# A change to a kernel

A Trainium2 kernel in raw Bass. Each change is traced through the code before it is run; then its result is given, and at the end why.

## The inputs

From the reference program:

~~~python
D_MODEL = 1024
BATCH = 1
SEQ = 512
DEPTH = 2
N_EVEN = (DEPTH + 1) // 2
N_ODD = DEPTH // 2
EPS = 1e-6
ROPE_THETA = 10000.0
BLOCK = 128
A_HEADS = 8
A_KV_HEADS = 2
A_GROUP = A_HEADS // A_KV_HEADS
A_HEAD_DIM = D_MODEL // 16
A_WINDOW = 128
A_WIDTH = A_HEADS * A_HEAD_DIM
A_KV_WIDTH = A_KV_HEADS * A_HEAD_DIM
B_WIDTH = D_MODEL // 2
POOL_WINDOWS = (2, 4, 8, 16)
B_GROUPS = len(POOL_WINDOWS)
B_GROUP_DIM = B_WIDTH // B_GROUPS
EVEN_IN = A_WIDTH + 2 * A_KV_WIDTH + B_WIDTH
C_HEADS = 8
C_NOPE = 64
C_ROPE = 32
C_VDIM = 64
C_Q_RANK = D_MODEL // 4
C_KV_RANK = D_MODEL // 8
C_WIDTH = C_HEADS * C_VDIM
D_WIDTH = D_MODEL // 2
D_BLOCKS = 8
D_BLOCK_DIM = D_WIDTH // D_BLOCKS
CONV_WIDTH = 4
LRU_C = 8.0
ODD_IN = C_Q_RANK + C_KV_RANK + C_ROPE + 2 * D_WIDTH
D_FF = 4 * D_MODEL
F32 = jnp.float32
DEPTH_2 = 1
PLE_DIM = 256
D_MIX = D_MODEL
HEAD_DIM = 64
RMS_EPS = 1e-6
CONV_W = D_MIX // 4
CONV_K = 3
NSA_HEADS = 6
NSA_KV_HEADS = 2
NSA_GROUP = NSA_HEADS // NSA_KV_HEADS
def setup_inputs(seed=0):
    out = dict(first_inputs(seed))
    for name, value in second_inputs(seed + 1).items():
        if name != "x":
            out[name + "_2"] = value
    return out
def setup_inputs(seed=0):
    import zlib
    import numpy as np
    out = dict(_drawn_inputs(seed))
    spreads = {}
    factors = {'e_norm_mix': 4.451,
     'e_sink': 8.0,
     'e_pool_scale': 4.474,
     'o_norm_mix': 3.407,
     'o_g_cq': 8.0,
     'o_g_ckv': 8.0,
     'o_conv_b': 10.306,
     'o_lru_ba': 64.0,
     'o_lru_bx': 64.0,
     'final_norm': 7.958,
     'conv_b_2': 28.294,
     'norm_mlp': 6.632,
     'norm_mix_2': 5.162,
     'cmp_pe_2': 23.27,
     'p_2': 8.0,
     'w_ple_gate_2': 8.0,
     'w_ple_proj_2': 8.0}
    for name, (base, spread) in spreads.items():
        noise = np.random.default_rng([zlib.crc32(name.encode()), seed]).standard_normal(out[name].shape)
        drawn = base * np.exp(spread * noise) if base else spread * noise
        out[name] = __import__('jax').numpy.asarray(drawn.astype(out[name].dtype))
    for name, factor in factors.items():
        out[name] = (out[name] * factor).astype(out[name].dtype)
    return out
~~~

## The kernel

This version passes the check below. Parts that the changes do not touch are left out, as marked.

~~~python
from contextlib import ExitStack
import concourse.bass as bass
import numpy as np
from concourse import mybir
F32 = mybir.dt.float32
F32R = mybir.dt.float32r
ALU = mybir.AluOpType
ACT = mybir.ActivationFunctionType
AX = mybir.AxisListType.X
P = 128
SEQ = 512
D = 1024
KT = D // P
TT = SEQ // P
FF = 4 * D
SUBS = 8
RING = 4
# ... lines 18 to 21 left out
MLA_HEADS, NOPE, ROPE = 8, 64, 32
NSA_R, HD = 3, 64
# ... lines 24 to 34 left out
LRU_UNITS = [0, 4, 1, 5, 2, 6, 3, 7]
# ... lines 36 to 38 left out
TILE0, SUB0, NTILES = {}, {}, {}
_t = _s = 0
for _name, _n, _k in STAGES:
    TILE0[_name], SUB0[_name], NTILES[_name] = _t, _s, _n
# ... lines 43 to 65 left out
BLOCK_END = block_ends()
# ... lines 67 to 76 left out
NORMS = [("even", 8), ("mlp0", 8), ("odd", 8), ("cq", 2), ("ckv", 1), ("mlp1", 8), ("final", 16),
         ("mix2", 0), ("out", 8)]
NORM, SQ0, NORM_TILES = {}, {}, dict(NORMS)
_t = 0
for _i, (_name, _n) in enumerate(NORMS):
    NORM[_name], SQ0[_name] = _i, _t
# ... lines 83 to 109 left out
def program(nc, x_t, stream, params, consts, ropes, invcnt, p_t, out_t):
    with ExitStack() as ctx:
        def sb(name, shape, dt=F32):
            return ctx.enter_context(nc.sbuf_tensor(name, shape, dt))
        def sem(name):
            return ctx.enter_context(nc.semaphore(name))
# ... lines 116 to 120 left out
        x = sb("x", [P, KT, SEQ])
        raw = sb("raw", [P, RING, D])
# ... lines 123 to 127 left out
        rms = sb("rms", [P, 3, SEQ])
# ... lines 129 to 134 left out
        gates = sb("gates", [P, TT * 32])
        small = sb("small", [P, 16, 8])
        std = sb("std", [P, len(NORMS), TT])
        rtok = sb("rtok", [P, len(NORMS), TT])
# ... lines 139 to 142 left out
        bank = [ctx.enter_context(nc.psum_tensor(f"bank{i}", [P, SEQ], F32)) for i in range(8)]
        raw_in = [sem(f"raw_in{i}") for i in range(RING)]
        hi_made, lo_made, block_used = sem("hi_made"), sem("lo_made"), sem("block_used")
        acc_full, z_ready = sem("acc_full"), sem("z_ready")
        split_hi, split_lo = sem("split_hi"), sem("split_lo")
        sq_ready, sq_used, sums_full = sem("sq_ready"), sem("sq_used"), sem("sums_full")
        std_ready, rtok_ready, rms_full, rms_ready = sem("std_ready"), sem("rtok_ready"), sem("rms_full"), sem("rms_ready")
# ... lines 150 to 155 stand in the diff
        o_out = sem("o_out")
        relu_made, mlp_hi, mlp_lo = sem("relu_made"), sem("mlp_hi"), sem("mlp_lo")
        src_ready = sem("src_ready")
        key_rope = sem("key_rope")
        decay_made, beta_sq, beta_made, gelu_made = (sem(s) for s in ("decay_made", "beta_sq", "beta_made", "gelu_made"))
        lam_act, sp_made = sem("lam_act"), sem("sp_made")
        silu_made, hid_in, hid_sig, hid_made, cmp_full, cmp_ready = (sem(s) for s in ("silu_made", "hid_in", "hid_sig", "hid_made", "cmp_full", "cmp_ready"))
        gates_turned, gates_ready = sem("gates_turned"), sem("gates_ready")
        log_den, lse_ready, lse_full, lse_exp = sem("log_den"), sem("lse_ready"), sem("lse_full"), sem("lse_exp")
        ls_max, ple_sig = sem("ls_max"), sem("ple_sig")
        vstep, y_ready, stored = sem("vstep"), sem("y_ready"), sem("stored")
# ... lines 167 to 169 left out
        def g(name, i=0, n=1):
            return par[:, PCOL[name][0] + i:PCOL[name][0] + i + n]
        ident = c("ident")
        def square_sum(name, m=0):
            return rms[:, 1 if name == "cq" or name == "final" and m % 2 == 0 else 2, :]
# ... lines 175 to 178 left out
        z0, z1, z2 = Z(0), Z(1), Z(2)
# ... lines 180 to 195 left out
        mla_k = [z1(i) for i in (12, 13, 16, 17, 20, 21, 24, 25)]
        mla_v = [z1(28), z1(29), arena[:, 7, :], arena[:, 15, :]]
        def decay_tmp(u):
            return z1(4 + u) if u < 4 else tmp[:, u - 4, :]
        def gate(kind, u):
            return 8 * (u // 4) + 4 * kind + u % 4
        def gate_tile(kind, u):
            return z1(12 + gate(kind, u))
# ... lines 204 to 211 left out
        def unit(u, family):
# ... lines 213 to 227 left out
            if "r" in u:
                qt, br = u["qt"], u["branch"]
                n = N_CMP if br == 0 else P * (qt + 1)
                col = 32 * qt + 9 * u["g"] + 3 * u["r"] + br
                return dict(q=z2(8 + u["r"])[b, P * qt:P * (qt + 1)], n=n,
                            k=cmpk[b, 0:N_CMP] if br == 0 else z2(11 + 2 * br)[b, 0:n],
                            mask=c("cmpmask", 32 * qt, 32 * qt + N_CMP) if br == 0 else c("causal", 640 - n, 640),
                            scale=HD ** -0.5, sink=None,
                            v=[cmpv[0:N_CMP, b]] if br == 0 else
                              [z2(12 + 2 * br)[:, P * t + b.start:P * t + b.stop] for t in range(qt + 1)],
                            out=(b.start, P * qt), gate=gates[:, col:col + 1], first=br == 0, last=br == 2)
# ... lines 239 to 241 left out
            return dict(q=z2(21 + gi)[b, P * t:P * (t + 1)], k=z2(24 + gi)[b, P * lo:P * (t + 1)], n=P * (t + 1 - lo),
                        mask=mask, scale=HD ** -0.5, sink=None,
# ... lines 244 to 251 left out
        NORM_LAG, TURN_LAG, VALUE_LAG = 2, 3, 4
        SCORE_BANKS = {"even": (2, 3, 6), "mla": (2, 3, 6), "last": (2, 3, 6, 7)}
        def probs(i, n):
            return more[:, i % 4 - 2, 0:n] if i % 4 >= 2 else tmp[:, 2 + i % 4, 0:n]
        def groups_after(family, step):
            n = max(u["group"] for u in FAMILY[family]) + 1
            return [k for k in range(n) if last_of(family, k) + VALUE_LAG + 1 == step]
# ... lines 259 to 266 stand in the diff
                    sp.dma_start(raw[:, j, :], stream[RING * i + j]).then_inc(raw_in[j], 16)
            for m in range(KT):
                sp.wait_ge(y_ready, m + 1)
                sp.dma_start(out_t[P * m:P * (m + 1), :], arena[:, m, :]).then_inc(stored, 16)
            sp.wait_ge(stored, 16 * KT)
        @block.gpsimd
        def _(pool):
            with pool.Fori(0, NBLOCKS // RING) as i:
                for j in range(RING):
                    pool.wait_ge(hi_made, RING * i + (j + 1))
                    pool.tensor_tensor(w_lo[:, j, :], raw[:, j, :], w_hi[:, j, :].bitcast(F32),
                                       ALU.subtract).then_inc(lo_made, 1)
        @block.tensor
        def _(pe):
# ... lines 281 to 291 left out
            def head(stage, op, norm, after_down=False):
                t0, b0 = TILE0[stage], SUB0[stage] // SUBS
                for k in range(KT):
                    need_split(op, k)
                    for i in range(HEAD):
# ... lines 297 to 301 left out
                        if k == KT - 1:
                            mm.then_inc(acc_full, 1)
# ... lines 304 to 306 left out
            def linear(name, operand, n=SEQ, subs=None, after=None, headed=0):
# ... lines 308 to 312 left out
                for i in range(headed, ntiles):
# ... lines 314 to 324 left out
                    mm.then_inc(acc_full, 1)
# ... lines 326 to 332 left out
            def norm_sums(name):
                pe.wait_ge(sq_used, SQ0[name] + NORM_TILES[name])
                kinds = 2 if name == "final" else 1
                for col in range(TT * kinds):
                    t = col % TT
                    mm = pe.matmul(bank[2 if name == "ckv" else 0][:, col:col + 1],
                                   square_sum(name, col // TT)[:, P * t:P * (t + 1)], c("ones"),
                                   start=col == 0, stop=col == TT * kinds - 1, skip_group_check=True)
                mm.then_inc(sums_full, 1)
            def norm_spread(name):
                pe.wait_ge(rtok_ready, NORM[name] + 1)
                if name == "mix2":
                    pe.wait_ge(rms_ready, NORM[name])
                for t in range(TT):
                    mm = pe.matmul(bank[3 if name == "ckv" else 1][:, P * t:P * (t + 1)], rtok[:, NORM[name], t:t + 1].broadcast_to([P, P]), ident,
# ... lines 348 to 350 left out
            def rotate(n, tile, ready, rot, m, b):
                pe.wait_ge(z_ready, ready)
                if b == 7:
                    pe.wait_ge(roped, n)
                elif n >= 2:
                    pe.wait_ge(roped, n - 1)
                pe.matmul(bank[b][0:m, :], rot[0:m, 0:m], tile[0:m, :], start=True, stop=True).then_inc(rot_full, 1)
            def turn_values(tiles):
                for tile, ready in tiles:
                    pe.wait_ge(z_ready, ready)
                    if turn_count[0] >= 2:
                        pe.wait_ge(v_tok, turn_count[0] - 1)
                    for t in range(TT):
                        mm = pe.transpose(bank[turn_count[0] % 2][:, P * t:P * (t + 1)], tile[:, P * t:P * (t + 1)], ident)
                    mm.then_inc(turned, 1)
                    turn_count[0] += 1
            def attention(family, beside=lambda step: None):
                units, u0 = FAMILY[family], UNIT0[family]
# ... lines 369 to 375 stand in the diff
                        if step >= len(score_banks):
                            pe.wait_ge(masked, gu + 1 - len(score_banks))
                        pe.matmul(bank[score_banks[step % len(score_banks)]][:, 0:u["n"]], u["q"], u["k"], start=True, stop=True).then_inc(s_full, 1)
                    i = step - TURN_LAG - more_ahead
                    if 0 <= i < n:
                        u, gu = units[i], u0 + i
                        pe.wait_ge(p_ready, gu + 1)
                        if i >= 2:
                            pe.wait_ge(pt_ready, gu - 1)
                        for a in range(0, u["n"], P):
# ... lines 386 to 392 stand in the diff
                        grp = GROUP0[family] + u["group"]
                        if u["group"] >= 2 and units[i - 1]["group"] != u["group"]:
                            if family == "last":
                                pe.wait_ge(o_out, u["group"] - 1)
                            else:
                                pe.wait_ge(split_lo, SPLIT0["eattn" if family == "even" else "mattn"] + u["group"] - 1)
                        at, col = u["out"]
                        for b, v in enumerate(u["v"]):
                            kw = v.shape[0]
                            mm = pe.matmul(bank[grp % 2][at:at + 64, col:col + P], v,
# ... lines 403 to 406 left out
            def mlp(layer):
                op, arena0 = f"mlp{layer}", 16 * ((layer + 1) % 2)
                t0, b0 = TILE0[f"up{layer}"], SUB0[f"up{layer}"] // SUBS
                def up(i, j):
# ... lines 411 to 413 left out
                    for k in range(KT):
                        mm = product(bank[4 + (t0 + j) % 4][:, :], (b0 + j) % RING, k, *splits[op, k], k == 0, k == KT - 1)
                    mm.then_inc(acc_full, 1)
# ... lines 417 to 425 left out
                def down(i, j, first, last):
                    pe.wait_ge(lo_made, RING * i + (b1 + j + 1))
                    pe.wait_ge(mlp_lo, RING * i + (layer * FF // P + j + 1))
                    for m in (4, 5, 6, 7, 0, 1, 2, 3) if first else range(KT):
# ... lines 430 to 432 left out
                        if last:
                            mm.then_inc(acc_full, 1)
# ... lines 435 to 458 left out
            def beside_even(step):
                if step in (1, 9):
                    rotate_even(3 + step // 8)
                if step % 8 == 0 and step < len(EVEN):
                    pe.wait_ge(roped, 2 + step // 8)
            pe.wait_ge(v_tok, 1)
# ... lines 465 to 476 left out
            linear("oin_c", split_operand("odd"), after=lambda i: norm_sums("cq") if i == 2 else None)
            norm_sums("ckv")
            def spread_ranks(i):
                if i == 2:
                    norm_spread("cq")
                    norm_spread("ckv")
                    rotate(5, z1(3), TILE0["oin_c"] + 4, c("rot_mla"), 96, 2)
            linear("uq", split_operand("cq"), after=spread_ranks)
            for h in range(2):
                rotate(6 + h, mla_q[h], TILE0["uq"] + h + 1, c("rot_mla"), 96, 3 - h)
            linear("ukn", split_operand("ckv"))
            linear("uv", split_operand("ckv"))
            turn_values([(mla_v[i], TILE0["uv"] + i + 1) for i in range(4)])
            pe.wait_ge(v_tok, 5)
            pe.wait_ge(z_ready, TILE0["oout"])
            def beside_mla(step):
                h = step // 4 + 2
                if step % 4 == 1 and h < MLA_HEADS:
                    rotate(6 + h, mla_q[h], TILE0["uq"] + h + 1, c("rot_mla"), 96, 7)
                if step % 4 == 0 and step // 4 < MLA_HEADS:
                    pe.wait_ge(roped, 7 + step // 4)
                    pe.wait_ge(key_rope, step // 4 + 1)
            attention("mla", beside_mla)
            linear("oout", lambda i, k: (need_split("lru" if k >= 4 else "mattn", k % 4),
                                         splits["lru" if k >= 4 else "mattn", k % 4])[1])
            mlp(1)
            head("zin", "mix2", "final", after_down=True)
            norm_spread("final")
            norm_spread("mix2")
            def at_zin(n):
                if n == 8:
                    pe.wait_ge(silu_made, 1)
                    for t in range(TT):
# ... lines 510 to 512 left out
                if 11 <= n < 16:
                    pe.wait_ge(gates_ready, 1)
                    i = (14, 16, 27, 28, 29)[n - 11]
                    turn_values([(z2(i), TILE0["zin"] + ZIN.index(i) + 1)])
# ... lines 517 to 541 left out
            pe.wait_ge(v_tok, 10)
# ... lines 543 to 548 left out
            def out2_head(i, ks):
# ... lines 550 to 554 left out
                if ks[-1] == KT - 1:
                    mm.then_inc(acc_full, 1)
# ... lines 557 to 582 left out
        def _(act):
            prepared = [0]
            def prepare(n):
                while prepared[0] <= min(n, NBLOCKS - 1):
                    b = prepared[0]
                    act.wait_ge(raw_in[b % RING], 16 * (b // RING + 1))
                    if b >= RING:
                        what, count = BLOCK_END[b - RING]
                        act.wait_ge(acc_full if what == "tile" else block_used, count)
                    nc.scalar.activation(w_hi[:, b % RING, :], raw[:, b % RING, :], ACT.Copy).then_inc(hi_made, 1)
                    prepared[0] += 1
            def prepare_stage(name):
                i = [s[0] for s in STAGES].index(name)
                end = SUB0[STAGES[i + 1][0]] if i + 1 < len(STAGES) else NBLOCKS * SUBS
                prepare(end // SUBS - 1 + RING - 1)
            def hi_of(name, i, src, scale=1.0):
                nc.scalar.activation(splits[name, i][0], src, ACT.Copy, scale=scale).then_inc(split_hi, 1)
            def square(name, m, src, scale=1.0):
# ... lines 601 to 603 left out
                nc.scalar.activation(tmp[:, 4 + q % 2, :], src, ACT.Square, scale=scale).then_inc(sq_ready, 1)
            def root(name, n):
                nc.scalar.activation(unread[:, NORM[name]:NORM[name] + 1], c("ones"), ACT.Sqrt)
                order = [n for n, _ in NORMS if n != "mix2"]
                act.wait_ge(sums_full, order.index(name) + 1)
                nc.scalar.activation(std[:, NORM[name], :], bank[2 if name == "ckv" else 0][:, 0:TT], ACT.Sqrt, bias=c("eps"),
                                     scale=1.0 / n).then_inc(std_ready, 1)
            def norm(name, gain, ready, next_stage, stage=None):
                for m in range(KT):
# ... lines 613 to 621 stand in the diff
                return lambda m: act.wait_ge(z_ready, TILE0[stage] + m + 1)
            def attention(family, evacuate, beside=lambda step: None):
                units, u0 = FAMILY[family], UNIT0[family]
                n = len(units)
                for step in range(n + VALUE_LAG + 1):
                    beside(step)
                    if step < n:
# ... lines 629 to 635 left out
                        nc.scalar.activation(probs(step, w), tmp[:, step % 2, 0:w], ACT.Exp,
                                             bias=negm[:, step:step + 1], scale=-1.0,
                                             accum_out=den[:, step:step + 1]).then_inc(exp_done, 1)
                    i = step - TURN_LAG
                    if 0 <= i < n:
# ... lines 641 to 645 left out
                        nc.scalar.activation(tmp[0:m, 4 + i % 2, 0:w], bank[4 + i % 2][0:m, 0:w],
                                             ACT.Copy).then_inc(pt_ready, 1)
# ... lines 648 to 651 left out
            def mlp(layer):
# ... lines 653 to 655 left out
                def ahead(i, j, base, first=False):
                    b = base + j + RING - 1
                    act.wait_ge(raw_in[b % RING], 16 * i + 16 * (b // RING + 1))
                    if base == b0 or first:
                        act.wait_ge(acc_full, RING * i + (TILE0[f"up{layer}"] + base - b0 + j))
                    else:
                        act.wait_ge(block_used, RING * i + (used0 + j))
                    nc.scalar.activation(w_hi[:, b % RING, :], raw[:, b % RING, :], ACT.Copy).then_inc(hi_made, 1)
                def up(i, j, prepared_ahead=False):
# ... lines 665 to 667 left out
                    act.wait_ge(acc_full, t + 1)
# ... lines 669 to 677 left out
                for k in range(2):
                    act.wait_ge(z_ready, t0 + k + 1)
                    nc.scalar.activation(mlp_op[:, 0, k, :], src[:, SEQ * k:SEQ * (k + 1)], ACT.Copy).then_inc(mlp_hi, 1)
                for j in range(RING):
                    up(FF // P // RING - 1, j)
                def down(i, j):
                    ahead(i, j, b1)
                    act.wait_ge(z_ready, t1)
                    nc.scalar.activation(mlp_op[:, 0, (j + 1) % 2, :], src[:, bass.ds(SEQ * RING * i + SEQ * (j + 1), SEQ)],
                                         ACT.Copy).then_inc(mlp_hi, 1)
# ... lines 688 to 695 left out
                for j in range(RING):
                    if j < RING - 1:
                        down(FF // P // RING - 1, j)
                    else:
# ... lines 700 to 712 stand in the diff
                    act.dma_start(arena[:, 29:33, :], invcnt).then_inc(inv_in, 16)
                if m == KT - 1:
                    act.wait_ge(con_in, 16)
            norm("even", "g_even", arrived, "ein")
            nc.scalar.activation(small[:, 0, :], g("lam", 0, 8), ACT.Abs).then_inc(lam_act, 1)
            act.wait_ge(lam_act, 1)
            nc.scalar.activation(small[:, 1, :], small[:, 0, :], ACT.Exp, scale=-1.0).then_inc(lam_act, 1)
            for i in range(4):
                prepare(HEAD + RING - 1 + max(i - 1, 0))
                act.wait_ge(src_ready, i + 1)
                hi_of("pool", i, z0(14 + i))
            prepare_stage("ein")
            prepare_stage("pool")
            for i in range(4):
                act.wait_ge(z_ready, TILE0["pool"] + i + 1)
                hi_of("pooled", i, z0(10 + i))
            def even_out(k):
                if k == 0:
                    act.wait_ge(acc_full, TILE0["pool"] + 4)
                group_done("even", k)
                hi_of("eattn", k, bank[(GROUP0["even"] + k) % 2][:, :])
# ... lines 734 to 740 left out
            def xc_hi(part):
                for i in (2 * part, 2 * part + 1):
                    act.wait_ge(src_ready, 4 + i + 1)
                    if part:
                        act.wait_ge(acc_full, TILE0["oin_b"])
                    hi_of("xc", i, z1(28 + i))
            def gates_of(part):
                t0 = TILE0["lru_b" if part else "lru_a"]
                act.wait_ge(z_ready, t0)
                for i in range(2 * half):
                    act.wait_ge(acc_full, t0 + i + 1)
# ... lines 752 to 754 left out
            def decays_of(part):
                for i in range(half):
                    u = LRU_UNITS[half * part + i]
                    act.wait_ge(z_ready, TILE0["lru_b" if part else "lru_a"] + 2 * half)
                    nc.scalar.activation(decay_tmp(u), gate_tile(0, u), ACT.Exp,
                                         scale=small[:, 14, u:u + 1]).then_inc(decay_made, 1)
                    nc.scalar.activation(gate_tile(0, u), gate_tile(0, u), ACT.Tanh,
                                         scale=small[:, 15, u:u + 1]).then_inc(decay_made, 1)
                    if i == 1:
                        prepare(b + (14 if part else 11))
            def betas_of(part):
                for i in range(half * part, half * (part + 1)):
                    act.wait_ge(beta_sq, i + 1)
                    u = LRU_UNITS[i]
                    nc.scalar.activation(gate_tile(0, u), gate_tile(0, u), ACT.Sqrt, scale=-1.0).then_inc(beta_made, 1)
# ... lines 770 to 782 left out
            for m in range(2):
                act.wait_ge(z_ready, TILE0["oin_c"] + m + 1)
                square("cq", m, z1(m))
                hi_of("cq", m, z1(m), g("g_cq", m))
                prepare(b + 15 + m)
# ... lines 788 to 820 stand in the diff
                group_done("mla", k)
                hi_of("mattn", k, bank[(GROUP0["mla"] + k) % 2][:, :])
            attention("mla", mla_out, beside_mla)
            norm("mlp1", "g_mlp1", rows("oout"), "up1", "oout")
            mlp(1)
# ... lines 826 to 834 stand in the diff
            nc.scalar.activation(std[:, NORM["mix2"], :], small[:, 11, 0:TT], ACT.Sqrt, bias=c("eps"),
                                 scale=1.0 / D).then_inc(std_ready, 1)
            block0 = SUB0["zin"] // SUBS
            for n in range(33):
                prepare(block0 + n + min(max(n - 6, 0), 8) + RING - 1)
                if n == 3:
                    for i in range(4):
                        act.wait_ge(src_ready, 14 + i + 1)
                        hi_of("cmp", i, tmp[:, i, :])
                if n == 7:
                    act.wait_ge(z_ready, TILE0["zin"] + ZIN.index(17) + 1)
# ... lines 846 to 850 left out
                for i in {20: (6, 7), 26: (18, 19, 20, 30, 31, 32)}.get(n, ()):
                    act.wait_ge(z_ready, TILE0["zin"] + ZIN.index(i) + 1)
                    nc.scalar.activation(z2(i), z2(i), ACT.Silu).then_inc(silu_made, 1)
            for i in range(2):
                act.wait_ge(src_ready, 18 + i + 1)
                act.wait_ge(acc_full, TILE0["zin"] + 33)
                hi_of("conv2", i, z2(4 + i))
            def last_out(k):
                if k < NSA_R:
                    act.wait_ge(o_out, k + 1)
                    hi_of("nsa", k, z2(18 + k))
# ... lines 862 to 870 left out
            nc.scalar.activation(tmp[:, 5, :], tmp[:, 5, :], ACT.Exp, scale=-1.0).then_inc(lse_exp, 1)
# ... lines 872 to 876 left out
            for k in range(2):
                nc.scalar.activation(mlp_op[:, 0, k, :], arena[:, 24 + k, :], ACT.Copy).then_inc(mlp_hi, 1)
# ... lines 879 to 890 left out
        def _(dve):
            steps = [0]
            def mark(ins):
                ins.then_inc(vstep, 1)
                steps[0] += 1
                return steps[0]
            def step(ins):
                dve.wait_ge(vstep, mark(ins))
            TTn, TS, STT = nc.vector.tensor_tensor, nc.vector.tensor_scalar, nc.vector.scalar_tensor_tensor
            def lo_of(name, i, src, scale=None):
                e = SPLIT0[name] + i
                dve.wait_ge(split_hi, e + 1)
                hi, lo = splits[name, i]
                if scale is None:
                    return TTn(lo, src, hi.bitcast(F32), ALU.subtract).then_inc(split_lo, 1)
                return STT(lo, src, scale, hi.bitcast(F32), ALU.mult, ALU.subtract).then_inc(split_lo, 1)
            def spread(name, slot=0, then=None, gain=None):
                k = NORM[name]
                dve.wait_ge(std_ready, k + 1)
                if gain is None:
                    nc.vector.reciprocal(rtok[:, k, :], std[:, k, :]).then_inc(rtok_ready, 1)
                else:
                    step(nc.vector.reciprocal(small[:, 9, 0:TT], std[:, k, :]))
                    TTn(rtok[:, k, :], small[:, 9, 0:TT], gain, ALU.mult).then_inc(rtok_ready, 1)
# ... lines 915 to 918 left out
                nc.vector.tensor_copy(rms[:, slot, :], bank[3 if name == "ckv" else 1][:, :]).then_inc(rms_ready, 1)
                dve.wait_ge(rms_ready, k + 1)
            def add_square(name, m):
# ... lines 922 to 926 left out
                else:
                    dve.wait_ge(sq_used, q)
                    TTn(total, total, new, ALU.add).then_inc(sq_used, 1)
            def norm(name, gain, ready=None, taken_from=None):
                ahead = 2 if taken_from and taken_from.startswith("down") else 0
                for step_ in range(KT + ahead):
                    if taken_from and step_ < KT:
                        residual_tile(taken_from, step_)
                    m = step_ - ahead
                    if m < 0:
                        continue
# ... lines 938 to 949 stand in the diff
                t = TILE0[name] + i
                dve.wait_ge(acc_full, t + 1)
                return bank[4 + t % 4]
            def scaled(name, i, out, slot=0, m=P):
                src = taken(name, i)
                TTn(out[0:m, :], src[0:m, :], rms[0:m, slot, :], ALU.mult).then_inc(z_ready, 1)
            def residual_tile(name, m):
# ... lines 957 to 959 left out
                TTn(x[:, m, :], src[:, :], x[:, m, :], ALU.add).then_inc(z_ready, 1)
            def rotate(n, tile, m, b, scratch):
                dve.wait_ge(rot_full, n + 1)
                if n:
                    dve.wait_ge(roped, n)
# ... lines 965 to 967 left out
                TTn(tile[0:m, :], one, two, ALU.add).then_inc(roped, 1)
            values = [0]
            def turn_values(tiles):
                for tile in tiles:
                    values[0] += 1
                    dve.wait_ge(turned, values[0])
                    nc.vector.tensor_copy(tile, bank[(values[0] - 1) % 2][:, :]).then_inc(v_tok, 1)
            def attention(family, evacuate, beside=lambda step: None):
                units, u0 = FAMILY[family], UNIT0[family]
                n = len(units)
                for s in range(n + VALUE_LAG + 1):
# ... lines 979 to 983 left out
                    if s < n:
# ... lines 985 to 987 left out
                        if u["sink"] is not None:
                            col = small[:, 13, u["sink"]:u["sink"] + 1]
                            nc.vector.tensor_copy(tmp[:, s % 2, u["n"]:u["n"] + 1], col).then_inc(sink_put, 1)
                        dve.wait_ge(s_full, gu + 1)
                        nc.vector.tensor_tensor_reduce(
                            tmp[:, s % 2, 0:u["n"]], bank[SCORE_BANKS[family][s % len(SCORE_BANKS[family])]][:, 0:u["n"]], u["mask"], -u["scale"],
                            3e38 if u["sink"] is None else col, ALU.add, ALU.min, negm[:, s:s + 1]).then_inc(masked, 1)
# ... lines 995 to 1007 left out
            def mlp(layer):
# ... lines 1009 to 1013 left out
                def up(i, j):
                    dve.wait_ge(relu_made, RING * i + (layer * FF // P + j + 1))
                    TTn(tmp[:, j % 2, :], tmp[:, j % 2, :], rms[:, 1, :], ALU.mult).then_inc(vstep, 1)
# ... lines 1017 to 1036 left out
            def cut_conv(out, src, taps, w, bias, done=None):
# ... lines 1038 to 1040 left out
                for i in others:
                    a, b = max(0, -taps[i]), SEQ - max(0, taps[i])
                    ins = STT(out[:, a:b], src[:, a + taps[i]:b + taps[i]], w(i), out[:, a:b], ALU.mult, ALU.add)
                    if done is not None and i == others[-1]:
                        ins.then_inc(done, 1)
                    else:
                        step(ins)
            def log_decay():
# ... lines 1049 to 1061 left out
                TS(small[:, 14, :], small[:, 9, :], -LRU_C, None, ALU.mult).then_inc(sp_made, 1)
                TS(small[:, 15, :], small[:, 9, :], -LRU_C / 2, None, ALU.mult).then_inc(sp_made, 1)
            dve.wait_ge(par_in, 16)
            TS(small[:, 13, :], g("sink", 0, 8), -1.0, None, ALU.mult)
            norm("even", "g_even", lambda m: dve.wait_ge(x_in[m], 16))
            log_decay()
            wide = [tmp[:, 2 * i:2 * i + 2, :].rearrange("p a b -> p (a b)") for i in range(2)]
            def pool(grp):
                u = z0(6 + grp)
                dve.wait_ge(z_ready, TILE0["ein"] + EIN.index(6 + grp) + 1)
# ... lines 1072 to 1107 left out
            def beside_even(step):
                if step in (2, 10):
                    rotate_even(3 + step // 8)
                if step in (3, 4, 5, 6):
                    lo_of("pooled", step - 3, z0(10 + step - 3))
            def even_out(k):
                src = group_bank("even", k)
                lo_of("eattn", k, src[:, :])
# ... lines 1116 to 1120 left out
            def conv(j):
                dve.wait_ge(z_ready, TILE0["oin"] + j + 1)
                cut_conv(z1(28 + j), z1(4 + j), (-2, -1, 0, 1), lambda i: g("conv_w", 4 * i + j), g("conv_b", j),
                         src_ready)
            def lru_decay(pos):
                u = LRU_UNITS[pos]
                dve.wait_ge(decay_made, 2 * pos + 2)
# ... lines 1128 to 1133 stand in the diff
                step(TTn(ig, ig, z1(28 + u % 4), ALU.mult))
# ... lines 1135 to 1145 stand in the diff
            for j in range(2):
                scaled("oin", j, z1(OIN[j]))
                conv(j)
            scaled("oin", 2, z1(OIN[2]))
            for j in range(2):
                lo_of("xc", j, z1(28 + j))
            scaled("oin", 3, z1(OIN[3]))
            conv(2)
            scaled("oin", 4, z1(OIN[4]))
            conv(3)
            scaled("oin", 5, z1(OIN[5]))
            for j in range(2, 4):
                lo_of("xc", j, z1(28 + j))
            dve.wait_ge(z_ready, TILE0["oin_b"])
            for i in range(2):
                scaled("oin_b", i, z1(OIN[6 + i]))
                lru_decay(2 * i)
                lru_decay(2 * i + 1)
            dve.wait_ge(z_ready, TILE0["oin_c"])
            for i in range(2):
                lru_scan(2 * i)
                lru_scan(2 * i + 1)
                scaled("oin_c", i, z1(OIN[8 + i]))
                lru_sum(i)
            lru_decay(4)
            lru_decay(5)
            for m in range(2):
                add_square("cq", m)
                lo_of("cq", m, z1(m), g("g_cq", m))
            scaled("oin_c", 2, z1(OIN[10]))
            lru_decay(6)
# ... lines 1177 to 1206 stand in the diff
            attention("mla", mla_out, beside_mla)
            TTn(small[:, 12, :], g("g_final", 0, 8), g("g_mix2", 0, 8), ALU.mult).then_inc(src_ready, 1)
            values[0] += 4
            norm("mlp1", "g_mlp1", taken_from="oout")
            mlp(1)
            def second_norm():
                first = rtok[:, NORM["final"], :]
                step(TTn(small[:, 11, 4:8], first, first, ALU.mult))
                TTn(small[:, 11, 0:TT], small[:, 11, 4:8], bank[0][:, TT:2 * TT], ALU.mult).then_inc(src_ready, 1)
            norm("final", small[:, 12, :], taken_from="down1")
            spread("final", 1, then=second_norm)
            spread("mix2", gain=rtok[:, NORM["final"], :])
            def code_positions():
                for i in range(4):
# ... lines 1221 to 1225 left out
                    TTn(tmp[:, i, 0:CMP_STRIDE * n].rearrange("p (n i) -> p n i", i=CMP_STRIDE),
                        z2(11 + kv)[:, CMP_STRIDE * half:].rearrange("p (n i) -> p n i", i=CMP_STRIDE),
                        code.broadcast_to([P, n, CMP_STRIDE]), ALU.add).then_inc(src_ready, 1)
                for i in range(4):
                    lo_of("cmp", i, tmp[:, i, :])
# ... lines 1231 to 1234 left out
            for n, i in enumerate(ZIN):
# ... lines 1236 to 1238 left out
                if 21 <= i < 30 and gi:
                    src = taken("zin", n)
                    r = DILATIONS[gi]
                    TTn(residues(z2(i), r), dilate(src[:, :], r), dilate(rms[:, 0, :], r), ALU.mult).then_inc(z_ready, 1)
# ... lines 1243 to 1256 left out
                if n == 15:
                    for kv in range(2):
                        dve.wait_ge(block_used, BLOCK_END[SUB0[f"cmp{4 * kv + 3}"] // SUBS][1])
                        step(nc.vector.tensor_copy(hid[:, kv, :], bank[2 + kv][:, 0:32]))
                        TTn(hid[:, kv, :], hid[:, kv, :], bank[2 + kv][:, 32:64], ALU.add).then_inc(hid_in, 1)
# ... lines 1262 to 1305 left out
            TTn(tmp[:, 4, :], tmp[:, 4, :], z2(26), ALU.add).then_inc(ls_max, 1)
# ... lines 1307 to 1320 left out
            for m in range(KT):
# ... lines 1322 to 1326 left out
                TTn(x[:, m, :], x[:, m, :], tmp[:, 2, :], ALU.add).then_inc(z_ready, 1)
# ... lines 1328 to 1332 left out
            nc.vector.reciprocal(rtok[:, k, :], std[:, k, :]).then_inc(rtok_ready, 1)
            dve.wait_ge(rms_full, k + 1)
            for m in range(KT):
                STT(arena[:, m, :], x[:, m, :], g("g_out", m), bank[1][:, :], ALU.mult, ALU.mult).then_inc(y_ready, 1)
# ... lines 1337 to 1359 left out
def weight_stream(a):
# ... lines 1361 to 1374 left out
    lru = np.zeros((2, 2, 4, P, P), gates.dtype)
    lru[:, :, :, :64, :64] = gates[:, :, 0::2]
    lru[:, :, :, 64:, 64:] = gates[:, :, 1::2]
    lru = np.stack([lru[u // 4, kind, u % 4] for u in LRU_UNITS for kind in range(2)])
# ... lines 1379 to 1381 left out
    ukn = [P * h + i if i < 64 else -1 for h in range(MLA_HEADS) for i in range(P)]
# ... lines 1383 to 1401 left out
    stream = np.concatenate(out)
# ... lines 1403 to 1466 left out
~~~

## The check

Each version is built for the chip and then run in the instruction-level simulator with its race detector on. The run must end, and the outputs must be finite and agree with the reference within bounds. A version can fail by a data race, a semaphore race, a deadlock, NaN or inf, wrong values, a read of memory that it has not written, or a refusal by the build. The simulator fills memory that was never written with NaN and refuses most reads of bytes that still belong to an earlier tile.

## Change 1, to the kernel above

~~~diff
--- before.py
+++ after.py
@@ -150,6 +150,7 @@
         x_in = [sem(f"x_in{m}") for m in range(KT)]
         par_in, con_in, rope_in, inv_in, p_in = (sem(s) for s in ("par_in", "con_in", "rope_in", "inv_in", "p_in"))
         rot_full, roped = sem("rot_full"), sem("roped")
+        ckv_scaled = sem("ckv_scaled")
         turned, v_tok = sem("turned"), sem("v_tok")
         s_full, masked, sink_put, exp_done = sem("s_full"), sem("masked"), sem("sink_put"), sem("exp_done")
         p_ready, pt_full, pt_ready, pv_done = sem("p_ready"), sem("pt_full"), sem("pt_ready"), sem("pv_done")
@@ -259,8 +260,11 @@
         block = ctx.enter_context(nc.Block())
         @block.sync
         def _(sp):
-            for n in range(RING):
-                sp.dma_start(raw[:, n, :], stream[n]).then_inc(raw_in[n], 16)
+            for what, n in (("x", 0), ("w", 0), ("x", 1), ("w", 1), ("w", 2), ("x", 2), ("x", 3), ("w", 3)):
+                if what == "x":
+                    sp.dma_start(x[:, n, :], x_t[P * n:P * (n + 1), :]).then_inc(x_in[n], 16)
+                else:
+                    sp.dma_start(raw[:, n, :], stream[n]).then_inc(raw_in[n], 16)
             with sp.Fori(1, NBLOCKS // RING) as i:
                 for j in range(RING):
                     sp.wait_ge(lo_made, RING * i + (j + 1 - RING))
@@ -369,7 +373,7 @@
                 n = len(units)
                 score_banks = SCORE_BANKS[family]
                 more_ahead = len(score_banks) - 2
-                for step in range(n + VALUE_LAG + more_ahead):
+                for step in range(n + VALUE_LAG + more_ahead + 1):
                     beside(step)
                     if step < n:
                         u, gu = units[step], u0 + step
@@ -386,7 +390,7 @@
                             w = min(P, u["n"] - a)
                             mm = pe.transpose(bank[4 + i % 2][0:w, a:a + P], probs(i, SEQ)[:, a:a + w], ident)
                         mm.then_inc(pt_full, 1)
-                    i = step - VALUE_LAG - more_ahead
+                    i = step - VALUE_LAG - more_ahead - 1
                     if i >= 0:
                         u, gu = units[i], u0 + i
                         pe.wait_ge(pt_ready, gu + 1)
@@ -613,9 +617,8 @@
                     if stage:
                         prepare(SUB0[stage] // SUBS + m + RING - 1)
                     ready(m)
+                    hi_of(name, m, x[:, m, :], g(gain, m))
                     square(name, m, x[:, m, :])
-                    if gain:
-                        hi_of(name, m, x[:, m, :], g(gain, m))
                 prepare(SUB0[next_stage] // SUBS + HEAD)
                 root(name, D)
             def rows(stage):
@@ -700,13 +703,14 @@
                         ahead(FF // P // RING - 1, j, b1)
                 prepared[0] = b1 + FF // P + RING - 1
             act.dma_start(par[:, :], params).then_inc(par_in, 16)
-            for m in range(KT):
-                act.dma_start(x[:, m, :], x_t[P * m:P * (m + 1), :]).then_inc(x_in[m], 16)
             act.wait_ge(par_in, 16)
             def arrived(m):
                 if m < RING - 1:
                     prepare(m)
                 act.wait_ge(x_in[m], 16)
+                if m == 0:
+                    for i in range(4, KT):
+                        act.dma_start(x[:, i, :], x_t[P * i:P * (i + 1), :]).then_inc(x_in[i], 16)
                 if m == 3:
                     act.dma_start(con[:, :], consts).then_inc(con_in, 16)
                     act.dma_start(rope[:, :, :], ropes[0]).then_inc(rope_in, 16)
@@ -788,33 +792,34 @@
             act.wait_ge(z_ready, TILE0["oin_c"] + 3)
             square("ckv", 0, z1(2))
             root("cq", 2 * P)
-            act.wait_ge(acc_full, TILE0["oin_c"] + 4)
-            hi_of("ckv", 0, z1(2), g("g_ckv"))
             root("ckv", P)
             prepare(b + 17)
             betas_of(1)
+            act.wait_ge(acc_full, TILE0["oin_c"] + 4)
+            act.wait_ge(ckv_scaled, 1)
+            hi_of("ckv", 0, z1(2))
             for j in range(4):
                 nc.scalar.activation(z1(8 + j), z1(8 + j), ACT.Gelu_apprx_tanh).then_inc(gelu_made, 1)
             prepare_stage("uq")
-            prepare_stage("ukn")
+            act.wait_ge(roped, 6)
+            act.wait_ge(z_ready, TILE0["ukn"])
+            for h in range(MLA_HEADS):
+                t = TILE0["ukn"] + h
+                act.wait_ge(acc_full, t + 1)
+                nc.scalar.activation(mla_k[h][0:64, :], bank[4 + t % 4][0:64, :], ACT.Copy).then_inc(z_ready, 1)
+                nc.scalar.activation(mla_k[h][64:96, :], z1(3)[64:96, :], ACT.Copy).then_inc(key_rope, 1)
+                if h == 3:
+                    prepare_stage("ukn")
             prepare_stage("uv")
-            act.wait_ge(roped, 6)
-            for h in range(MLA_HEADS):
-                act.wait_ge(z_ready, TILE0["ukn"] + h + 1)
-                nc.scalar.activation(mla_k[h][64:96, :], z1(3)[64:96, :], ACT.Copy).then_inc(key_rope, 1)
             for i in range(4):
                 act.wait_ge(acc_full, TILE0["uv"] + i + 1)
                 nc.scalar.activation(mla_v[i], bank[4 + (TILE0["uv"] + i) % 4][:, :], ACT.Copy).then_inc(z_ready, 1)
             for i in range(4):
                 act.wait_ge(turned, 2 + i)
-                for t in range(TT):
-                    col = slice(P * t, P * (t + 1))
-                    ins = nc.scalar.activation(mla_v[i][:, col], bank[(1 + i) % 2][:, col], ACT.Copy,
-                                               scale=rtok[:, NORM["ckv"], t:t + 1])
-                ins.then_inc(v_tok, 1)
+                nc.scalar.activation(mla_v[i], bank[(1 + i) % 2][:, :], ACT.Copy).then_inc(v_tok, 1)
             def beside_mla(step):
-                if step in (4, 5, 6, 7):
-                    i = step - 4
+                if 9 <= step < 13:
+                    i = step - 9
                     act.wait_ge(src_ready, 8 + i + 1)
                     hi_of("lru", i, z1(8 + i))
             def mla_out(k):
@@ -826,9 +831,9 @@
             act.wait_ge(src_ready, 13)
             for m in range(KT):
                 act.wait_ge(z_ready, TILE0["down1"] + m + 1)
+                hi_of("mix2", m, x[:, m, :], small[:, 12, m:m + 1])
                 square("final", 2 * m, x[:, m, :])
                 square("final", 2 * m + 1, x[:, m, :], g("g_final", m))
-                hi_of("mix2", m, x[:, m, :], small[:, 12, m:m + 1])
             prepare(SUB0["zin"] // SUBS + HEAD)
             root("final", D)
             act.wait_ge(src_ready, 14)
@@ -938,12 +943,12 @@
                     if ready:
                         ready(m)
                     if name == "final":
+                        lo_of("mix2", m, x[:, m, :], gain[:, m:m + 1])
                         add_square(name, 2 * m)
                         add_square(name, 2 * m + 1)
-                        lo_of("mix2", m, x[:, m, :], gain[:, m:m + 1])
                     else:
+                        lo_of(name, m, x[:, m, :], g(gain, m))
                         add_square(name, m)
-                        lo_of(name, m, x[:, m, :], g(gain, m))
                 if name != "final":
                     spread(name)
             def taken(name, i):
@@ -1128,6 +1133,8 @@
                 e, r = decay_tmp(u), gate_tile(0, u)
                 step(STT(r, e, 1.0, r, ALU.add, ALU.mult))
                 STT(r, e, 1.0, r, ALU.add, ALU.mult).then_inc(beta_sq, 1)
+            def states(u):
+                return decay_tmp(u) if u < 4 else gate_tile(1, u)
             def lru_scan(pos):
                 u = LRU_UNITS[pos]
                 ig = gate_tile(1, u)
@@ -1135,11 +1142,11 @@
                 dve.wait_ge(beta_made, pos + 1)
                 step(TTn(ig, ig, gate_tile(0, u), ALU.mult))
                 back = slice(None, None, -1) if u >= 4 else slice(None)
-                ins = nc.vector.tensor_tensor_scan(decay_tmp(u)[:, back], decay_tmp(u)[:, back], ig[:, back], 0.0,
+                ins = nc.vector.tensor_tensor_scan(states(u)[:, back], decay_tmp(u)[:, back], ig[:, back], 0.0,
                                                    ALU.mult, ALU.add)
                 step(ins)
             def lru_sum(j):
-                step(TTn(decay_tmp(j), decay_tmp(j), decay_tmp(4 + j), ALU.add))
+                step(TTn(decay_tmp(j), decay_tmp(j), states(4 + j), ALU.add))
             def lru_gate(j):
                 dve.wait_ge(gelu_made, j + 1)
                 TTn(z1(8 + j), z1(8 + j), decay_tmp(j), ALU.mult).then_inc(src_ready, 1)
@@ -1177,30 +1184,31 @@
             lru_decay(7)
             add_square("ckv", 0)
             scaled("oin_c", 3, z1(OIN[11]))
-            lo_of("ckv", 0, z1(2), g("g_ckv"))
             spread("cq", 1)
             spread("ckv", 2)
+            STT(z1(2), z1(2), g("g_ckv"), rms[:, 2, :], ALU.mult, ALU.mult).then_inc(ckv_scaled, 1)
             dve.wait_ge(rope_in, 32)
             dve.wait_ge(z_ready, TILE0["oin_c"] + 4)
             rotate(5, z1(3), 96, 2, (tmp[:, 0, :], tmp[:, 1, :]))
             for h in range(MLA_HEADS):
                 scaled("uq", h, mla_q[h], 1, 96)
+                if h == 1:
+                    lo_of("ckv", 0, z1(2))
                 if h in (3, 5):
-                    lru_scan(h + 1)
-                    lru_scan(h + 2)
-                    lru_sum(h // 2 + 1)
+                    lru_scan(h // 2 * 2 + 3)
             for h in range(2):
                 rotate(6 + h, mla_q[h], 96, 3 - h, (more[:, 2, :], more[:, 3, :]))
-            for h in range(MLA_HEADS):
-                scaled("ukn", h, mla_k[h], 2, 64)
             def beside_mla(step):
-                if step < 4:
-                    lru_gate(step)
+                if step in (3, 7):
+                    lru_scan(4 if step == 3 else 6)
+                    lru_sum(2 + step // 4)
+                if step in (1, 2, 5, 9):
+                    lru_gate((1, 2, 5, 9).index(step))
                 h = (step - 2) // 4 + 2
                 if step % 4 == 2 and h < MLA_HEADS:
                     rotate(6 + h, mla_q[h], 96, 7, (more[:, 2, :], more[:, 3, :]))
-                if step in (4, 5, 6, 7):
-                    lo_of("lru", step - 4, z1(8 + step - 4))
+                if 9 <= step < 13:
+                    lo_of("lru", step - 9, z1(8 + step - 9))
             def mla_out(k):
                 src = group_bank("mla", k)
                 lo_of("mattn", k, src[:, :])
~~~

### Trace

1. Hunks in order.
- New semaphore `ckv_scaled`.
- SP now issues `x` tiles 0..3 between the four first `raw` blocks.
- PE attention: the value stage lags one more step, and the loop has one more trip.
- ACT `norm`: `hi_of` comes before `square`, and `if gain` is gone.
- ACT start: `x` tiles 4..7 are issued inside `arrived(0)`.
- ACT odd layer: `hi_of("ckv")` moves behind `betas_of(1)` and `ckv_scaled`. ACT takes over the `ukn` evacuation (banks 4..7 to `mla_k`, `z_ready`). The `mla_v` copy loses its `rtok` scale. The `lru` splits move to steps 9..12.
- ACT and DVE final norm, and DVE `norm`: the split comes before the square.
- DVE: `states(u)` sends the scans of units 4..7 to `gate_tile(1, u)`.
- DVE: new in-place `STT` on `z1(2)`; scans, sums, gates and `lo_of` are rescheduled; the `ukn` loop is removed.

2. Input DMAs. Each `x_in[m]` gets one DMA of 16: m=0..3 from SP, 4..7 from ACT. `arrived(0)` runs `prepare(0)` (`raw_in[0]`), waits `x_in[0]`, then issues 4..7. `arrived(4)` waits for a DMA already issued. DVE waits `x_in[m]` itself. No semaphore is shared by two input DMAs in flight, so a partial count cannot pass a wait.

3. Norm order. Can the swap lock ACT and DVE? ACT does hi(m), then square(m), whose scratch `tmp[:, 4 + q % 2, :]` is reused after two squares. DVE does lo(m) behind `split_hi`, then add_square(m) behind the square. Square(m) needs at most add_square(m-2), which needs only hi(m-2) and square(m-2). In the final norm two squares follow each hi: square(2m) needs add_square(2m-2), which needs lo(m-1) and so hi(m-1), already issued. No cycle. The old DVE code already called `g(gain, m)` unconditionally, and the printed ACT calls all give a gain.

4. PE attention indices, `mla`: n=32, more_ahead=1. Steps run 0..37 and i = step-6. Step 6 gives 0, step 20 gives 14, step 37 gives 31. For `last`, more_ahead=2, last i = (n+6)-7 = n-1. Every unit is covered.

5. Does the extra lag close a circle? The ACT copy of pt i at ACT step i+3 reuses `tmp[:, 4 + i % 2]` and so needs value i-2, now at PE step i+4 for `mla`. Ahead of it PE needs masked count i+2 (DVE through step i+1), `p_ready` i+1 (DVE step i+2, exp i) and `pt_ready` i-1. ACT has issued exp up to i+3. At i=10: masked 12, p_ready 11, pt_ready 9, all reachable. For `last` the bank count and lead both grow by one, leaving the same masked count.
Group evacuation with last unit L: both engines reach it at step L+5. Value L needs masks through L+3, `p_ready` L+3 (DVE step L+4) and `pt_ready` L+1 (ACT step L+3). All precede it. The PE call of the `last` family is left out, so the slack of any callback is not seen.

6. PE callback in `mla`: at step 4a PE wants `roped` 7+a. DVE ropes head a at step 4a-6, with heads 0 and 1 beforehand. `key_rope` is wholly issued before ACT enters attention. Closed.

7. Is the new `ckv_scaled` wait a deadlock? DVE produces it after `spread("ckv", 2)`, needing PE's `norm_spread("ckv")`, which sits after `uq` tile i==2. So the `uq` weights through tile 2 must be prepared before ACT blocks. The stages table is left out. Counting from the tile counts: oin 6 blocks, lru_a 1, oin_b 2, lru_b 1, oin_c 4, so `uq` holds b+14 and b+15 if `b` is oin's first block. The calls `prepare(b + 15 + m)` and `prepare(b + 17)` agree: b+17 reuses the slot of b+13, the last oin_c block. Both `uq` blocks are made before the wait. `betas_of(1)` needs `lru_decay(7)`, which DVE issues before the spreads. `root("ckv")` needs sums from PE directly after oin_c, and DVE's `add_square("ckv")` comes earlier.

8. The `STT` itself: SBUF tile, `[P,1]` scalar, SBUF tile, all starting at partition 0; legal. Its `z1(2)` write follows ACT's square read through `std_ready`. The previous DVE write is ordered through `z_ready`, ACT and `std_ready`. `rms[:, 2, :]` is read after `rms_ready` k+1. `hi_of` waits `ckv_scaled`; `lo_of` waits `split_hi`. The acc_full+4 guard on the split slot remains. Split order cq 0, cq 1, ckv is unchanged.
Arithmetic: token scale and gain enter before both `ukn` and `uv`, so dropping `rms` from keys and `rtok` from values leaves the same products.

9. ACT's `ukn` loop. `act.wait_ge(z_ready, TILE0["ukn"])` means all DVE increments through `uq` have landed; DVE's next `z_ready` belongs to `oout`. Two producers therefore never overlap. h=0: acc_full t+1, read bank `4+t%4` rows 0:64, increment. h=3: `prepare_stage("ukn")` goes to b+19, needing block b+15, finished `uq`. Even a need for all of `ukn` could be met there: tile 7 reuses tile 3's bank, just evacuated. h=7 frees the rest. `ukn` block b+16 was made earlier. DVE's concurrent rotations use banks 3 and 2, not 4..7, so there is no collision.

10. The removed DVE waits on `ukn` carried nothing else: PE still waits `z_ready` at `TILE0["oout"]` before attention.

11. LRU schedule. Positions 4..7 are units 2,6,3,7. During `uq`, h=3 runs scan(5) and h=5 runs scan(7), reading tmp 2 and 3 and writing z1(26), z1(27). Steps 3 and 7 run scan(4)/sum(2) and scan(6)/sum(3). Gates fall at steps 1,2,5,9: gate 2 after sum 2, gate 3 after sum 3. The pending tiles are z1(6), z1(7), 14, 15, 18, 19, 26, 27, 30, 31. `mla_k` uses 12,13,16,17,20,21,24,25 and `mla_v` uses 28,29, disjoint by z1 number. Units 4 and 5 put states in z1(24), z1(25), summed before `uq`, so ACT's key writes come later.

12. Does attention overwrite decays in tmp 2 and 3? Both are consumed in the `uq` loop. ACT's first exp follows `masked` from DVE. That is exactly what moving the results to `states(u)` secures. The scan's output on its second input is element-aligned, and the sum is stepped.

13. Aliasing: whether `mla_q`, `arena[:, 7, :]` or `arena[:, 15, :]` overlap z1(2) or the pending tiles depends on left-out lines. Nothing printed shows an overlap.

14. `lru` splits: ACT steps 9..12 need src_ready 9..12; DVE produces the last at its step 9 before its `lo_of`. At step 9 ACT's callback runs before its exp, and gate 0 is long done. The first `mattn` evacuation is at step 12, if two heads make a group, after ACT's callback. The DVE order in that step is left out; `lo_of` of lru 3 waits only for ACT's callback in either order.

15. Weighing: no fault follows from the printed lines. The riskiest new access is the late scan of units 2 and 3 during attention, beside ACT-written keys. The `mla_k` index list keeps the keys apart, and `states(u)` clears tmp 2 and 3. The riskiest wait is `ckv_scaled`, covered by `prepare(b + 17)`. Hidden aliases remain the doubt. The forecast is that the version will pass.

Verdict before the run: it passes the check (chance of passing: 77 in 100).

### Result

The version failed with a data race.

~~~text
PsumBankConflict: PSUM bank conflict (core 0): PE WRITE(bank2) and the earlier DVE READ(bank2) both use PSUM bank 2, partitions 0-31, and nothing orders them: the earlier instruction is DVE instruction #523 and engine PE is only synchronized with DVE instructions through #521.
Prior Instruction I-9010 : DVE TensorTensor out=[dt.float32@more_52_set+1536:[[2048, 96], [1, 512]]] in=[dt.float32@bank2_set:[[512, 96], [1, 512]], dt.float32@rope_set+512:[[1024, 96], [1, 512]]] op=AluOpType.mult  update:S[vstep]++1
Current Instruction I-2156 :  PE Matmult wait:S[key_rope]>=1 out=[dt.float32@bank2_set:[[512, 128], [1, 512]]] in=[dt.float32@arena_set+14336:[[25088, 96], [1, 512]], dt.float32@arena_set:[[25088, 96], [1, 128]]] start_tensor_calc=True stop_tensor_calc=True tile_size=(128, 128) tile_position=(0, 0)  update:S[s_full]++1
~~~

## Trying a fix

The current instruction is PE's first `mla` score, into bank 2, the first of `SCORE_BANKS["mla"]`. The prior one, DVE #523, multiplies bank 2 by `rope` in `rotate(6 + h, mla_q[h], 96, 3 - h, ...)` at h=1, rotation 7. That rotation ends with `roped` at 8. Of `roped`, `beside_mla(0)` waits only for 7, rotation 6, hence DVE through #521. Formerly DVE's `scaled("ukn", ...)` followed both rotations, so `z_ready` at `TILE0["oout"]` also covered bank 2. The change removed that loop, and ACT now supplies those counts after waiting only through `uq`. Trace step 10 missed this ordering. PE needs `roped` 8 before scoring. A wait before attention supplies it and leaves ACT's new work intact. Bank 3 at step 1 is covered by `roped` 7; rotation 8 also waits for 8.

~~~diff
--- before.py
+++ after.py
@@ -494,4 +494,5 @@
             pe.wait_ge(v_tok, 5)
             pe.wait_ge(z_ready, TILE0["oout"])
+            pe.wait_ge(roped, 8)
             def beside_mla(step):
                 h = step // 4 + 2
~~~

Count 8 comes after DVE's bank 2 read and before any attention score, so the conflict closes. PE has already issued rotations 6 and 7, and DVE reaches both before its attention loop, so the wait closes no circle; count 9 needs PE's later rotation 8. The remaining risk is a hidden fault: the late scans beside `arena[:, 7, :]` and `arena[:, 15, :]`, whose aliases are left out, or the `last` family's callbacks. A pass is likelier than not. Chance of passing: 75 in 100.

The patched version passed the check.

The run confirms that waiting for `roped` 8 closes the race, and the check finds no second fault; the patched version was not run on a chip. The patch cures the fault and keeps the whole change; it gives up only the overlap of the first score with rotation 7's end. "after waiting only through `uq`" is too narrow: ACT also waits `roped` 6 and each `ukn` tile's `acc_full`, neither covering that read.

## Why change 1 failed

The rule, in the Trainium skill's page "PSUM — Partial Sum Buffer", is that PE and DVE must be ordered per bank and 32-partition quadrant. Before the change, the order came from who made the `ukn` increments, not from the count awaited. On a chip an overlap raises `PSUM_COLLISION` and can spoil the rotated query. How often the two would overlap was not measured.

The trace in hindsight. Step 10 looked at what the removed block waited for, not at what its increments proved to PE. The `z_ready` wait stayed textually the same while its producer changed from DVE to ACT.

Step 6 had the right numbers, "`roped` 7+a" and "heads 0 and 1 beforehand", but closed only the deadlock question. Step 9 named "banks 3 and 2" for the rotations and compared them only with ACT's banks 4..7. Setting `3 - h` beside `"mla": (2, 3, 6)` would have shown the pair.

Step 11's list of pending tiles is also incomplete. By `gate_tile`, units 6 and 7 still need `z1(22)` and `z1(23)` for kind 0, and `lru_gate` still needs `z1(4)`, `z1(5)` and `z1(8)` to `z1(11)`. None of these is in `mla_k` or is `z1(28)` or `z1(29)` of `mla_v`, so the disjointness by `z1` number stands.

Step 15's "no fault follows from the printed lines" is false: the rotation banks, the score banks, the `roped` waits and the removed `ukn` loop are all printed.

To carry over. When a block of instructions moves to another engine, list every wait on the semaphore it increments and ask which earlier work of the old engine that wait also covered. Here that includes PSUM banks reused by the next PE phase.
